# A change to a kernel

A Trainium2 kernel in raw Bass. Each change is traced through the code before it is run; then its result is given, and at the end why.

## The inputs

From the reference program:

~~~python
D_MODEL = 1024
BATCH = 1
SEQ = 512
DEPTH = 1
DEC_BATCH = 8
DEC_SEQ = 1
PAST_LEN = 2048
PAGE_SIZE = 128
RET_HEADS = 4
RET_DK = 128
RET_DV = 128
RET_WIDTH = RET_HEADS * RET_DV
RET_CHUNK = 128
ROPE_BASE = 10000.0
DIFF_HEADS = 4
DIFF_DH = 64
DIFF_DV = 2 * DIFF_DH
DIFF_WIDTH = DIFF_HEADS * DIFF_DV
DIFF_SCALE = DIFF_DH ** -0.5
Q_BLOCK = 128
MIX_WIDTH = RET_WIDTH + DIFF_WIDTH
IN_SIZES = (RET_HEADS * RET_DK, RET_HEADS * RET_DK, RET_WIDTH, RET_WIDTH,
            DIFF_HEADS * 2 * DIFF_DH, DIFF_HEADS * 2 * DIFF_DH, DIFF_WIDTH)
IN_WIDTH = sum(IN_SIZES)
IN_SPLITS = tuple(int(v) for v in np.cumsum(IN_SIZES)[:-1])
N_BUCKETS = 32
MAX_DISTANCE = 128
MEM_LEN = 256
MEM_HEADS = 4
MEM_DH = D_MODEL // MEM_HEADS
PEER_HEADS = 8
N_KEYS = 128
N_EXPERTS = N_KEYS * N_KEYS
PEER_TOPK = 16
PEER_DQ = 256
PEER_DHALF = PEER_DQ // 2
PEER_BLOCK = 128
PEER_V_SCALE = 0.2
EPS = 1e-6
NEG_INF = -1e30
kernel_name = "hybrid_retention_diffattn_peer_step"
~~~

The reference program's inputs, by name, type and shape:

~~~text
x_prompt: float32 [1, 512, 1024]
x_sample: float32 [8, 1, 1024]
mem_prompt: float32 [1, 256, 1024]
cache_diff_k: float32 [1, 160, 128, 4, 2, 64]
cache_diff_v: float32 [1, 160, 128, 4, 128]
page_table: int32 [8, 16]
state_ret: float32 [1, 8, 4, 128, 128]
cache_mem_k: float32 [1, 8, 256, 4, 256]
cache_mem_v: float32 [1, 8, 256, 4, 256]
g_mix: float32 [1, 1024]
w_in: float32 [1, 1024, 3584]
w_out: float32 [1, 1024, 1024]
lam_q1: float32 [1, 64]
lam_k1: float32 [1, 64]
lam_q2: float32 [1, 64]
lam_k2: float32 [1, 64]
rel_bias: float32 [32, 4]
g_cross: float32 [1, 1024]
g_mem: float32 [1, 1024]
w_mq: float32 [1, 1024, 1024]
w_mk: float32 [1, 1024, 1024]
w_mv: float32 [1, 1024, 1024]
w_mo: float32 [1, 1024, 1024]
g_ffn: float32 [1, 1024]
w_pq: float32 [1, 1024, 2048]
sub_keys: float32 [1, 8, 2, 128, 128]
peer_u: float32 [1, 16384, 1024]
peer_v: float32 [1, 16384, 1024]
g_final: float32 [1024]
~~~

## The kernel

This version passes the check below. Parts that the changes do not touch are left out, as marked.

~~~python
from contextlib import ExitStack
import math
import numpy as np
import concourse.bass as bass
from concourse import mybir
F32 = mybir.dt.float32
U32 = mybir.dt.uint32
I32 = mybir.dt.int32
ALU = mybir.AluOpType
ACT = mybir.ActivationFunctionType
AX = mybir.AxisListType
P = 128
D = 1024
KD = D // P
SEQ = 512
NBLK = SEQ // P
DB = 8
NB = NBLK + 1
SMP = NBLK
ROWS = [P] * NBLK + [DB]
# ... lines 21 to 31 left out
GRP = PAGES // PPG
# ... lines 33 to 35 left out
NEG = -1e30
# ... lines 37 to 39 left out
PH = 8
NSUB = 2 * PH
NK = 128
# ... lines 43 to 56 left out
CW = _o
def shape_constants():
# ... lines 59 to 112 left out
    past[0, 5] = 1.0
    put("past", past, NBUCKET)
    put("even", hc % 2 == 0, HC)
    put("odd", hc % 2 == 1, HC)
# ... lines 117 to 123 stand in the diff
for _n, _w in LAYOUT:
    BASE[_n] = _o
    _o += _w
SBW = _o
KEYS_AHEAD = 16
RING = 3
PSUM_TURN, PSUM_JOB = 0, 4
GROUPS = ([0], list(range(1, NB)))
WTILES = ([("w_in", 512 * c, k) for c, k in ((4, "dq"), (5, "dk"), (6, "dv"))]
# ... lines 133 to 137 left out
JOBS = [(t, u) for t, (_, _, k) in enumerate(WTILES) if k[0:2] != "pq"
# ... lines 139 to 151 left out
def first_tile(kind):
    return next(t for t, w in enumerate(WTILES) if w[2] == kind)
def tile_no(kind, b, g=0):
    return TILES.index((kind, b, g))
# ... lines 156 to 176 stand in the diff
          y_prompt, y_sample, new_k_p, new_v_p, state_p, mk_p, mv_p, new_k_s, new_v_s, state_s):
    weights = {"w_mk": w_mk, "w_mv": w_mv, "w_in": w_in, "w_out": w_out, "w_mq": w_mq, "w_mo": w_mo, "w_pq": w_pq}
    with ExitStack() as ctx:
        A = ctx.enter_context(nc.sbuf_tensor("arena", [P, SBW], F32))
        PS = ctx.enter_context(nc.psum_tensor("ps", [P, 8, 512], F32))
        s = {n: ctx.enter_context(nc.semaphore(n)) for n in SEMS}
        def at(region, off, n):
            return A[:, BASE[region] + off:BASE[region] + off + n]
        def const(name):
            return at("const", CO[name][0], CO[name][1])
# ... lines 187 to 193 stand in the diff
        sel = const("sel").rearrange("p (b m) -> p b m", b=DB)
        mask8 = const("mask8").rearrange("p (b j) -> p b j", b=DB)
        dmask = const("dmask").rearrange("p (b j) -> p b j", b=DB)
        XTM = at("xtm", 0, 8 * 256).rearrange("p (k t) -> p k t", k=KD)
        XT = at("xt", 0, 8 * 520).rearrange("p (k t) -> p k t", k=KD)
        W = [at("w", 4096 * i, 4096).rearrange("p (k n) -> p k n", k=KD) for i in range(2)]
        G = at("g", 0, 1024)
        GM = at("t", 0, 1024)
        XN = [at("t", 2048 + 1024 * i, 1024) for i in range(2)]
        X0 = at("r1", 0, 7 * 1024).rearrange("p (u d) -> p u d", u=7)
        DQT = at("r1", 0, H * TOK).rearrange("p (h t) -> p h t", h=H)
        DKT = at("r1", 2560, H * TOK).rearrange("p (h t) -> p h t", h=H)
        HR = at("r1", 0, NB * D).rearrange("p (b d) -> p b d", b=NB)
        DV = at("r2", 0, 2560).rearrange("p (b d) -> p b d", b=NB)
        RK = at("r2", 2560, 2560).rearrange("p (b d) -> p b d", b=NB)
        RG = at("r2", 5120, 2560).rearrange("p (b d) -> p b d", b=NB)
        QR = at("r2", 0, NB * D).rearrange("p (b d) -> p b d", b=NB)
        DIF = at("r3", 0, 2560).rearrange("p (b d) -> p b d", b=NB)
        MSTAGE = [at("r2", 2560 + 512 * i, 512) for i in range(4)]
        SLOT = [at("ring", 2048 * i, 2048) for i in range(RING)]
        S = at("s", 0, 1024)
        TOE = at("toe", 0, 2048).rearrange("p (h c) -> p h c", h=H)
        DVS = at("dvs", 0, 512)
# ... lines 217 to 221 left out
        RSC = at("t", 1024, 512)
        STATE = at("t", 1536, 512)
        ROT_A, ROT_B = at("t", 2048, 512), at("t", 2560, 512)
        KEXP = [at("t", 2048 + 512 * i, 512) for i in range(2)]
# ... lines 226 to 233 stand in the diff
        pt_f, kv_idx = small(32), small(32)
        nmx, zsum = small(4), small(4)
        bias_s = small(24).rearrange("p (j h) -> p j h", j=6)
        sself, sself_e = small(HC), small(DB * HC).rearrange("p (b c) -> p b c", b=DB)
        sself_m = small(DB * HC).rearrange("p (b c) -> p b c", b=DB)
        colmax, mcol = small(64), small(1)
        esum = small(DB * HC).rearrange("p (b c) -> p b c", b=DB)
        rz, coef = small(DB), small(1)
        cl = small(DB * DB).rearrange("p (b j) -> p b j", b=DB)
        hss = small(NB * 8).rearrange("p (b h) -> p b h", b=NB)
        mdiag = small(64)
        TABB = at("t", 1024, 512).rearrange("p (h m) -> p h m", h=H)
        PTAB = at("t", 1536, DB * PAGES)
        LROW = at("ring", 0, H * TL).rearrange("p (h c) -> p h c", h=H)
# ... lines 248 to 265 left out
        for g, blocks in enumerate(GROUPS):
# ... lines 267 to 274 left out
        def w_arrived(eng, t):
            eng.wait_ge((s["w_loaded0"], s["w_loaded1"])[t % 2], 16 * (t // 2 + 1))
        tile_in = (s["tile_in0"], s["tile_in1"], s["tile_in2"])
# ... lines 278 to 283 left out
        MKT = at("ring", 2048, 2048).rearrange("p (k m) -> p k m", k=KD)
# ... lines 285 to 290 left out
        cneg, csum = small(2 * H), small(2 * H)
        ccol, cesum = at("s", 128, DB * H), at("s", 160, DB * H)
        cmd = at("s", 192, DB * H)
        cmx = at("s", 224, 1)
        crz = at("s", 232, DB)
        ccl = at("s", 240, DB * DB).rearrange("p (b j) -> p b j", b=DB)
        SKR = at("t", 0, 2048).rearrange("p (x d) -> p x d", x=NSUB)
# ... lines 298 to 303 stand in the diff
        HOT = at("t", 512, 512)
        BV, BI = at("t", 1024, TOPK), at("t", 1040, TOPK)
        AF, CF, AU, CU = (at("t", 1056 + TOPK * i, TOPK) for i in range(4))
        TIF, GAC = at("t", 1120, 2 * TOPK), at("t", 1152, 2 * TOPK)
        bsum, bmax = at("t", 1184, PH), at("t", 1192, PH)
        SELECT_LINKS = 12
        IDX = at("const", CW - NB * NSEL, NB * NSEL).rearrange("p (b k) -> p b k", b=NB)
# ... lines 311 to 316 left out
        dots, gl, WCH = small(CHUNK), small(CHUNK), small(CHUNK)
        ICH = [small(CHUNK) for _ in range(2)]
# ... lines 319 to 325 left out
        mtile_in = (s["mtile_in0"], s["mtile_in1"])
# ... lines 327 to 339 left out
        assert sum(n for _, n in PLACES) == HALF_STEPS
        block = ctx.enter_context(nc.Block())
        @block.sync
        def _(sp):
# ... lines 344 to 379 left out
                            sp.wait_ge(*((s["tile_used_dve"], DB * GRP + bb + 1) if before == "mk" else (s["cpv_done"], bb + 1)))
# ... lines 381 to 383 left out
                            sp.wait_ge(s["tile_used_pe"], DB * (GRP + 1))
# ... lines 385 to 391 left out
                        sp.wait_ge(s["rqp_ready"], NSUB * int(before[2]) + 4 * (t - 1 - first_tile(before)))
# ... lines 393 to 406 left out
        def _(pool):
# ... lines 408 to 411 left out
                    pool.wait_ge(s["tile_used_dve"] if dve else s["tile_used_pe"], c)
# ... lines 413 to 458 left out
        def _(act):
            steps = [0]
            def link(ins):
                steps[0] += 1
                ins.then_inc(s["astep"], 1)
                act.wait_ge(s["astep"], steps[0])
            def sumsq(stage, rows_of, junk):
                if stage == 0:
                    act.wait_ge(s["ss_cleared"], 1)
                last = None
                for u, r, src in rows_of:
                    last = act.activation(junk[0:r, :], src, ACT.Square, accum_out=ss[stage][0:r, u:u + 1])
                    if u < rows_of[-1][0]:
                        link(last)
                last.then_inc(s["sumsq_done"], 1)
                act.wait_ge(s["inv_done"], stage + 1)
                act.activation(rstd[stage], rstd[stage], ACT.Sqrt).then_inc(s["rstd_done"], 1)
# ... lines 476 to 509 left out
            def take_extra(j):
# ... lines 511 to 514 left out
                name, c0, _ = WTILES[t]
# ... lines 516 to 533 left out
            for st in range(NBLK * H + 1):
# ... lines 535 to 544 left out
                if st >= 1:
                    q = st - 1
                    n = P * (q // H + 1)
                    act.wait_ge(s["wmat_turned"], q + 1)
                    if q >= 2:
                        act.wait_ge(s["av_done"], q - 1)
                    act.copy(WT[q % 2][:, 0:n], PS[:, 6, 0:n]).then_inc(s["wT_ready"], 1)
                    if q % H == H - 1:
                        act.wait_ge(s["av_done"], q + 1)
                        act.copy(DIF[:, q // H, :], PS[:, 7, :]).then_inc(s["dif_taken"], 1)
            act.wait_ge(s["rowsT_done"], 3 * NB)
            for b in range(NB):
                take(first_job("rv") + b, DV[0:ROWS[b], b, :])
            act.wait_ge(s["s_scored"], 1)
            act.activation(S, S, ACT.Exp).then_inc(s["sexp_done"], 1)
            act.wait_ge(s["sarg_ready"], 1)
            act.activation(sself_e[0:DB], sself_e[0:DB], ACT.Exp).then_inc(s["sexp_done"], 1)
            for b in range(DB):
                n = tile_no("st", b)
                act.wait_ge(s["ns_ready"], b + 1)
                act.dma_start(state_s[0, b].rearrange("h d e -> d h e"),
                              SLOT[n % RING][:, 0:512].rearrange("p (h e) -> p h e", h=H)).then_inc(ns_stored[n % RING], 16)
            act.wait_ge(s["ret_state"], NBLK)
            act.dma_start(state_p[0, 0].rearrange("h d e -> d h e"), STATE.rearrange("p (h e) -> p h e", h=H)
                          ).then_inc(s["state_stored"], 16)
            for n, (b0, b1) in enumerate(((0, NBLK), (SMP, NB))):
                act.wait_ge(s["hsq_ready"], n + 1)
                act.activation(hss[:, b0:b1, :], hss[:, b0:b1, :], ACT.Sqrt).then_inc(s["hrstd_done"], 1)
                for b in range(b0, b1):
                    xt_block(N_MIX + b, b)
            junk = PS[:, 6:8, :].rearrange("p a c -> p (a c)")
            def h_rows(blocks):
                return [(b, ROWS[b], HR[0:ROWS[b], b, :]) for b in blocks]
            def peer_half_steps(g, place):
                for n in half_steps_at(place) if g else ():
# ... lines 580 to 585 stand in the diff
            for g, blocks in enumerate(GROUPS):
                prompt = [b for b in blocks if b != SMP]
                for i in range(2 * len(blocks)):
                    peer_half_steps(g, ("mix", i))
                act.wait_ge(s["job_taken_dve"], taken_by(first_job(f"mq{g}") - 1)[1])
                sumsq(1 + 2 * g, h_rows(blocks), junk)
                peer_half_steps(g, ("turned keys", 0))
                for b in blocks:
                    xt_block(N_EV["cross", b], b)
                for i, j in enumerate(j for j in range(len(JOBS)) if job_kind(j) == f"mq{g}"):
                    t, b = JOBS[j]
                    c0 = WTILES[t][1]
                    take(j, QR[0:ROWS[b], b, c0:c0 + 512])
# ... lines 599 to 601 left out
                for st in prompt + [prompt[-1] + 1]:
                    if st in prompt:
                        act.wait_ge(s["cmax_ready"], st + 1)
                        if st >= 2:
                            act.wait_ge(s["ce_turned"], st - 1)
# ... lines 607 to 610 left out
                        last.then_inc(s["cexp_done"], 1)
                    if st > prompt[0]:
                        q = st - 1
                        act.wait_ge(s["ce_turned"], q + 1)
                        if q >= 2:
                            act.wait_ge(s["co_ready"], q - 1)
                        act.copy(CET[q % 2], PS[:, 4:6, :].rearrange("p a c -> p (a c)")).then_inc(s["ceT_ready"], 1)
                    peer_half_steps(g, ("cross", st))
                if g:
                    for b in range(DB):
                        peer_half_steps(g, ("mk", b))
                    act.wait_ge(s["cs_scored"], 1)
                    act.activation(CS, CS, ACT.Exp, scale=MSCALE).then_inc(s["csexp_done"], 1)
                    for b in range(DB):
                        peer_half_steps(g, ("mv", b))
                for b in blocks:
                    xt_block(N_EV["o", b], b)
                for i in range(2 * len(blocks)):
                    peer_half_steps(g, ("mo", i))
                act.wait_ge(s["job_taken_dve"], taken_by(max(j for j in range(len(JOBS)) if job_kind(j) == f"mo{g}"))[1])
                sumsq(2 + 2 * g, h_rows(blocks), junk)
                for b in blocks:
                    xt_block(N_EV["ffn", b], b)
                peer_half_steps(g, ("ffn", 0))
                peer_half_steps(g, ("ffn", 1))
                tokens = sum(ROWS[b] for b in blocks)
                for x in range(NSUB):
                    act.wait_ge(s["rqp_ready"], NSUB * g + x + 1)
# ... lines 639 to 646 stand in the diff
                act.activation(gl, dots, ACT.Gelu).then_inc(s["gelu_done"], 1)
                act.wait_ge(s["weight_ready"], c + (NCH * blk + 1))
                for k in range(CHUNK):
                    act.wait_ge(s["v_used"], c * CHUNK + (CHUNK * NCH * blk + k + 1))
                    act.activation(DIAG[k], ident, ACT.Copy, scale=WCH[:, k:k + 1]).then_inc(s["diag_ready"], 1)
            with act.Fori(0, PH) as h:
                act.wait_ge(s["sarg_ready"], h + 3)
                act.activation(GE, GH, ACT.Exp, accum_out=gsum).then_inc(s["sexp_done"], 1)
                for half in range(2):
                    chunk(1, h * 2 + half)
            gate_exp(2)
            for blk in range(2, NBLK):
# ... lines 659 to 668 stand in the diff
            def link(ins):
                steps[0] += 1
                ins.then_inc(s["vstep"], 1)
                dve.wait_ge(s["vstep"], steps[0])
            def tt(out, a, b, op):
                return dve.tensor_tensor(out, a, b, op)
            def invert(stage):
                dve.wait_ge(s["sumsq_done"], stage + 1)
                link(dve.tensor_scalar(rstd[stage], ss[stage], 1.0 / D, EPS, ALU.mult, ALU.add))
                dve.reciprocal(rstd[stage], rstd[stage]).then_inc(s["inv_done"], 1)
                dve.wait_ge(s["rstd_done"], stage + 1)
            def normed(stage, u, r, src, gain, dst):
                return dve.scalar_tensor_tensor(out=dst[0:r, :], in0=src, scalar=rstd[stage][0:r, u:u + 1],
                                                in1=gain[0:r, :], op0=ALU.mult, op1=ALU.mult)
            for x in ss:
                dve.memset(x, 1.0)
            dve.memset(hss[:, :, :], 1.0).then_inc(s["ss_cleared"], 1)
            dve.wait_ge(s["ss_cleared"], 1)
            invert(0)
            dve.wait_ge(s["gains_loaded"], 16)
            for u in range(7):
                if u >= 2:
                    dve.wait_ge(s["turned"], u - 1)
                r = DB if u == 6 else P
                normed(0, u, r, X0[0:r, u, :], GM if u < NMEM else G, XN[u % 2]).then_inc(s["xn_ready"], 1)
            dve.wait_ge(s["const_loaded"], 16)
            dve.wait_ge(s["small_loaded"], 16 * 6)
# ... lines 696 to 700 left out
            dve.tensor_copy(kv_idx.bitcast(U32), pt_f).then_inc(s["kvidx_ready"], 1)
# ... lines 702 to 706 left out
            dve.tensor_reduce(lsum, lv[:, :, 0, :], AX.X, ALU.add).then_inc(s["lam_sums"], 1)
# ... lines 708 to 712 left out
            dve.tensor_copy(bias_s, PS[:, 7, 0:24].rearrange("p (j h) -> p j h", j=6)).then_inc(s["past_ready"], 1)
# ... lines 714 to 727 left out
                                  SLOT[n % RING].rearrange("p (x d) -> p x d", d=DH), AX.X, ALU.add).then_inc(s["tile_used_dve"], 1)
            keys = [(b, g) for b in range(DB) for g in range(GRP)]
            dve.wait_ge(s["job_taken_act"], taken_by(first_job("dq") + SMP)[1])
            dve.tensor_copy(SRQ[0:DB, :], RK[0:DB, SMP, :]).then_inc(s["sq_saved"], 1)
# ... lines 732 to 739 left out
            dve.tensor_copy(DVS[0:DB, :], DV[0:DB, SMP, :]).then_inc(s["srow_saved"], 1)
# ... lines 741 to 753 left out
                    dve.tensor_reduce(nmx[:, z], SC[st % 2][:, :, 0:n], AX.X, ALU.max, negate=True).then_inc(s["nmax_ready"], 1)
# ... lines 755 to 766 left out
            def rotary(j, dst, tq):
# ... lines 768 to 770 left out
                src = PS[0:r, PSUM_JOB + j % 2, :].rearrange("p (x d) -> p x d", d=64)
# ... lines 772 to 799 left out
            for g in range(GRP):
                for j in range(TPR):
                    src = bias_s[:, j if g == GRP - 1 else 4, :].unsqueeze(2).broadcast_to([P, H, 2])
# ... lines 803 to 824 left out
            dve.tensor_scalar(mdiag[0:64, :], ident[0:64, 0:64], mcol[0:64, :], None, ALU.mult).then_inc(s["maxdiag_ready"], 1)
# ... lines 826 to 832 left out
            dve.tensor_reduce(esum, S4.rearrange("p b x c -> p b c x"), AX.X, ALU.add).then_inc(s["esum_ready"], 1)
# ... lines 834 to 859 left out
            dve.wait_ge(s["tile_used_pe"], DB)
            dve.tensor_copy(RK[0:DB, SMP, :], PS[0:DB, 7, :]).then_inc(s["ret_rows"], 1)
# ... lines 862 to 875 left out
                    dve.tensor_copy(STATE, PS[:, 3, :]).then_inc(s["ret_state"], 1)
# ... lines 877 to 903 left out
            for b in range(DB):
                dve.wait_ge(s["pv_done"], b + 1)
                if b == 0:
                    dve.wait_ge(s["tile_used_pe"], DB)
                if b >= 2:
                    dve.wait_ge(s["dif_row_ready"], b - 1)
                tt(OM[b % 2][0:HC, :], PS[0:HC, 4 + b % 2, :], const("hmask")[0:HC, :], ALU.mult).then_inc(s["om_ready"], 1)
            dve.wait_ge(s["dif_row_ready"], DB)
            link(dve.tensor_copy(DIF[0:DB, SMP, :], PS[0:DB, 6, :]))
            head_norm(SMP, NB, (at("t", 2048, 512), at("t", 2560, 512)))
            def residual(kind, g):
                for i, j in enumerate(j for j in range(len(JOBS)) if job_kind(j) == kind + str(g)):
                    t, b = JOBS[j]
                    c0, r = WTILES[t][1], ROWS[b]
                    dve.wait_ge(s["job_ready"], j + 1)
                    tt(HR[0:r, b, c0:c0 + 512], HR[0:r, b, c0:c0 + 512], PS[0:r, PSUM_JOB + j % 2, :], ALU.add
                       ).then_inc(s["job_taken_dve"], 1)
                    peer_half_steps(g, (kind, i))
            def peer_half_steps(g, place):
                for n in half_steps_at(place) if g else ():
                    c = n // 2
                    if n % 2 == 0:
                        for k in range(CHUNK):
                            dve.wait_ge(uv_in[0][k], 16 * (c + 1))
                            dve.tensor_tensor_reduce(VSLOT[k], VSLOT[k], QR[:, 0, :], 1.0, 0.0, ALU.mult, ALU.add,
                                                     dots[:, k:k + 1]).then_inc(s["u_used"], 1)
                    else:
                        dve.wait_ge(s["gelu_done"], c + 1)
                        tt(WCH, gl, GATE[:, 0, CHUNK * c:CHUNK * c + CHUNK], ALU.mult).then_inc(s["weight_ready"], 1)
                        dve.wait_ge(s["weight_ready"], c + 1)
                        for k in range(CHUNK):
                            dve.wait_ge(uv_in[1][k], 16 * (c + 1))
# ... lines 936 to 946 stand in the diff
            def select_head(order, b, h):
                r, k = ROWS[b], [0]
                def slink(ins, alone=False):
                    k[0] += 1
                    steps, before = (s["head_steps"], 0) if order == 1 else (s["select_steps"], order - (order > 1))
# ... lines 952 to 956 left out
                cand, work = CAND[0:r], CAND2[0:r]
                slink(tt(cand.rearrange("p (a c) -> p a c", a=TOPK), v1.unsqueeze(2).broadcast_to([r, TOPK, TOPK]),
                         v2.unsqueeze(1).broadcast_to([r, TOPK, TOPK]), ALU.add), alone=True)
                bv, bi = BV[0:r], BI[0:r].bitcast(U32)
# ... lines 961 to 996 left out
            for g, blocks in enumerate(GROUPS):
                prompt = [b for b in blocks if b != SMP]
# ... lines 999 to 1001 left out
                    dve.tensor_copy(MKT[:, 2 * e:2 * e + 2, :].rearrange("p k m -> p (k m)"), PS[:, e, :]).then_inc(s["mkT_done"], 1)
# ... lines 1003 to 1017 left out
                        dve.tensor_scalar(cneg[:, z], cneg[:, z], MSCALE, None, ALU.mult).then_inc(s["cmax_ready"], 1)
# ... lines 1019 to 1027 left out
                if g:
# ... lines 1029 to 1035 left out
                                          ).then_inc(s["tile_used_dve"], 1)
                        peer_half_steps(g, ("mk", b))
                    dve.wait_ge(s["tile_used_dve"], DB * GRP + DB)
                    dve.tensor_reduce(ccol.rearrange("p (b h) -> p b h", b=DB), CS4.rearrange("p b j h -> p b h j"), AX.X, ALU.max
                                      ).then_inc(s["ccolmax_ready"], 1)
                    dve.wait_ge(s["ccolmax_turned"], 1)
                    link(dve.tensor_reduce(cmx[0:32, :], PS[0:32, 4, 0:P], AX.X, ALU.max))
                    dve.tensor_scalar(cmd[0:32, :], ident[0:32, 0:32], cmx[0:32, :], None, ALU.mult).then_inc(s["cmaxdiag_ready"], 1)
                    dve.wait_ge(s["cmaxbc_ready"], 1)
                    tt(CS4, CS4, PS[:, 5, 0:32].rearrange("p (b h) -> p b h", b=DB).unsqueeze(2).broadcast_to([P, DB, NMEM, H]),
                       ALU.subtract).then_inc(s["cs_scored"], 1)
                    dve.wait_ge(s["csexp_done"], 1)
                    dve.tensor_reduce(cesum.rearrange("p (b h) -> p b h", b=DB), CS4.rearrange("p b j h -> p b h j"), AX.X, ALU.add
                                      ).then_inc(s["cesum_ready"], 1)
                    dve.wait_ge(s["cz_ready"], 1)
                    link(dve.reciprocal(crz[0:H, :], PS[0:H, 4, 0:DB]))
                    tt(ccl[0:H], mask8[0:H], crz[0:H, :].unsqueeze(2).broadcast_to([H, DB, DB]), ALU.mult).then_inc(s["ccoef_ready"], 1)
                    for b in range(DB):
                        dve.wait_ge(s["cpv_done"], b + 1)
                        if b >= 2:
                            dve.wait_ge(s["crow_ready"], b - 1)
                        tt(COM[b % 2][0:H, :], PS[0:H, 2 * (b % 2):2 * (b % 2) + 2, :].rearrange("p a c -> p (a c)"),
                           const("hmask4")[0:H, :], ALU.mult).then_inc(s["com_ready"], 1)
                        peer_half_steps(g, ("mv", b))
                    dve.wait_ge(s["crow_ready"], DB)
                    dve.tensor_copy(QR[0:DB, SMP, :], PS[0:DB, 6:8, :].rearrange("p a c -> p (a c)")).then_inc(s["crow_ready"], 1)
                residual("mo", g)
                invert(2 + 2 * g)
                dve.wait_ge(s["gains_loaded"], 16 * (3 + 2 * g))
                dve.wait_ge(s["turned"], N_EV["ffn", blocks[0]])
                for b in blocks:
                    normed(2 + 2 * g, b, ROWS[b], HR[0:ROWS[b], b, :], G, QR[:, b, :]).then_inc(s["xn_ready"], 1)
                peer_half_steps(g, ("ffn", 0))
                for e in range(0 if g else 4):
                    dve.wait_ge(s["sk_turned"], e + 1)
                    dve.tensor_copy(SKT[:, 4 * e:4 * e + 4, :].rearrange("p x k -> p (x k)"), PS[:, e, :]).then_inc(s["skT_done"], 1)
                peer_half_steps(g, ("ffn", 1))
# ... lines 1073 to 1095 stand in the diff
                        select_head(0, 0, x // 2)
                    peer_half_steps(g, ("router", x))
                if g:
                    dve.wait_ge(s["rs_taken"], 2 * NSUB)
                    select_head(1, 1, 0)
                else:
                    gates(0, 0)
                if g == 0:
                    dve.memset(mcol[0:1, :], 0.0).then_inc(s["u_used"], CHUNK)
                    dve.memset(coef[0:1, :], 0.0).then_inc(s["v_used"], CHUNK)
            def add_expert_rows(b):
                banks = 6 if b == SMP else 2 * (b % 2)
                r = ROWS[b]
                dve.wait_ge(s["v_used"], CHUNK * (NCH * min(b + 1, NBLK) + 1 + (b == SMP)))
                tt(HR[0:r, b, :], HR[0:r, b, :], PS[0:r, banks:banks + 2, :].rearrange("p a c -> p (a c)"), ALU.add
                   ).then_inc(s["y_ready"], 1)
            def dot_products(blk, c, h2):
                for k in range(CHUNK):
                    dve.wait_ge(uv_in[0][k], h2 * 32 + 16 * (NCH * blk + c + 1))
                    dve.tensor_tensor_reduce(WSLOT[k], WSLOT[k], QR[:, blk, :], 1.0, 0.0, ALU.mult, ALU.add,
                                             dots[:, k:k + 1]).then_inc(s["u_used"], 1)
            def weights_wanted(blk, c, h2):
                dve.wait_ge(s["gelu_done"], h2 * 2 + (NCH * blk + c + 1))
                dve.wait_ge(s["v_used"], h2 * (2 * CHUNK) + CHUNK * (NCH * blk + c + 1))
            def head_of_block_1(h, last=False):
                top = GATE[:, 1, bass.ds(h * TOPK, 1)].broadcast_to([P, TOPK])
                tt(GH, GATE[:, 1, bass.ds(h * TOPK, TOPK)], top, ALU.subtract).then_inc(s["sarg_ready"], 1)
                dot_products(1, 0, h)
                dve.wait_ge(s["sexp_done"], h + 4)
                dve.nop(nofuse=True)
                dve.reciprocal(rgate, gsum).then_inc(s["head_gate"], 1)
                dve.wait_ge(s["head_gate"], h + 1)
                dve.nop(nofuse=True)
                for half in range(2):
# ... lines 1130 to 1132 left out
                    dve.scalar_tensor_tensor(out=WCH, in0=GE[:, CHUNK * half:CHUNK * half + CHUNK], scalar=rgate, in1=gl,
                                             op0=ALU.mult, op1=ALU.mult).then_inc(s["weight_ready"], 1)
                    if half == 0 and not last:
                        select_head(1, 1, h + 1)
                select_head(2, 2, h)
            with dve.Fori(0, PH - 1) as h:
# ... lines 1139 to 1145 stand in the diff
                        weights_wanted(blk, half, h)
                        tt(WCH, gl, GATE[:, blk, bass.ds(h * (2 * CHUNK) + half * CHUNK, CHUNK)], ALU.mult).then_inc(s["weight_ready"], 1)
# ... lines 1148 to 1153 stand in the diff
            dve.wait_ge(s["sel_ready"], NB)
            for b in range(DB):
                dve.wait_ge(uv_in[0][b], 16 * (NCH * NBLK + 1))
                dve.wait_ge(s["xb_ready"], b + 1)
                x = PS[:, 4 + 2 * (b % 2):6 + 2 * (b % 2), :].rearrange("p a c -> p (a c)")
                dve.tensor_tensor_reduce(WSLOT[b], WSLOT[b], x, 1.0, 0.0, ALU.mult, ALU.add, sdot[:, b:b + 1]).then_inc(s["u_used"], 1)
            add_expert_rows(NBLK - 1)
            dve.wait_ge(s["gelu_done"], NCH * NBLK + 1)
# ... lines 1162 to 1171 stand in the diff
                if n >= 2:
                    pe.wait_ge(s["xt_done"], n - 1)
                tb = turn_banks(n)
                for k, c in enumerate(chunks):
                    last = pe.transpose(tb[:, P * k:P * k + r], c, ident[0:r, 0:r])
                last.then_inc(s["turned"], 1)
            def pieces(row, r):
                return [row[0:r, P * k:P * k + P] for k in range(row.shape[-1] // P)]
            pe.wait_ge(s["ident_loaded"], 16)
            for n in range(TURN):
                pe.wait_ge(s["xn_ready"], n + 1)
                r = DB if n == 6 else P
                turn(n, pieces(XN[n % 2], r), r)
            pe.wait_ge(s["const_loaded"], 16)
            pe.wait_ge(s["past_ready"], 1)
            for h in range(H):
                if h:
                    pe.wait_ge(s["line_row"], h)
                    pe.wait_ge(s["line_cols"], h)
                pe.matmul(PS[:, 6, :], TABB[0:NBUCKET + 1, h, :], const("line")[0:NBUCKET + 1, 0:512], start=True, stop=True)
                pe.matmul(PS[:, 7, 0:TL - 512], TABB[0:NBUCKET + 1, h, :], const("line")[0:NBUCKET + 1, 512:TL],
                          start=True, stop=True).then_inc(s["line_ps"], 1)
            pe.wait_ge(s["line_row"], H)
# ... lines 1195 to 1197 left out
            last.then_inc(s["past_ps"], 1)
            pe.wait_ge(s["xt_done"], TURN)
            def job(j):
                t, u = JOBS[j]
                r = P if job_kind(j) == "mem" else ROWS[u]
                xt = XTM if job_kind(j) == "mem" else XT
# ... lines 1204 to 1227 left out
                    pe.wait_ge(s["tile_used_dve"], GRP * (b - 1))
# ... lines 1229 to 1294 left out
            pe.wait_ge(s["tile_used_dve"], GRP * DB)
# ... lines 1296 to 1315 left out
                last.then_inc(s["tile_used_pe"], 1)
# ... lines 1317 to 1356 left out
                    last.then_inc(s["tile_used_pe"], 1)
# ... lines 1358 to 1367 left out
            for g, blocks in enumerate(GROUPS):
                prompt = [b for b in blocks if b != SMP]
# ... lines 1370 to 1420 left out
                if g:
                    for b in range(DB):
                        if b >= 2:
                            pe.wait_ge(s["tile_used_dve"], DB * GRP + b - 1)
# ... lines 1425 to 1446 left out
                    for b in range(DB):
                        if b >= 2:
                            pe.wait_ge(s["com_ready"], b - 1)
# ... lines 1450 to 1454 left out
                        last.then_inc(s["cpv_done"], 1)
# ... lines 1456 to 1458 left out
                for b in blocks:
                    if b < NBLK:
                        pe.wait_ge(s["co_taken"], b + 1)
                    else:
                        pe.wait_ge(s["crow_ready"], DB + 1)
# ... lines 1464 to 1466 left out
                for i, b in enumerate(blocks):
                    pe.wait_ge(s["xn_ready"], TURN + (2 + len(blocks) if g else 1) + i + 1)
                    turn(N_EV["ffn", b], pieces(QR[:, b, :], ROWS[b]), ROWS[b])
                xt_ready(N_EV["ffn", blocks[-1]] + 1)
                if g == 0:
                    pe.wait_ge(s["sk_loaded"], 16)
                    for e in range(4):
                        for k in range(4):
                            last = pe.transpose(PS[:, e, P * k:P * k + P], SKR[:, 4 * e + k, :], ident)
                        last.then_inc(s["sk_turned"], 1)
                    pe.wait_ge(s["skT_done"], 4)
                tokens, first = sum(ROWS[b] for b in blocks), P * blocks[0]
                def router_scores(x):
# ... lines 1480 to 1485 stand in the diff
                                         QPT[x % 2][:, P * b - first:P * b - first + r], SKT[:, x, :], start=True, stop=True)
                    last.then_inc(s["rs_ready"], 1)
                for x in range(NSUB):
                    t = first_tile(f"pq{g}") + x // 4
                    w_arrived(pe, t)
                    if x >= 2:
                        pe.wait_ge(s["rqp_taken"], NSUB * g + x - 1)
# ... lines 1493 to 1495 left out
                    last.then_inc(s["rqp_ready"], 1)
                    if x >= 1:
                        router_scores(x - 1)
                router_scores(NSUB - 1)
            def open_group(bank, r):
                for i in range(2):
                    last = pe.matmul(PS[0:r, bank + i, :], zeros[:, 0:r], const("decayT"), start=True, stop=False, skip_group_check=True)
                return last
            for blk in range(1, NBLK):
                bank = 2 * (blk % 2)
                if blk > 2:
# ... lines 1507 to 1512 stand in the diff
                        pe.wait_ge(uv_in[1][k], c * 16 + 16 * (NCH * blk + 1))
                        pe.wait_ge(s["diag_ready"], c * CHUNK + (CHUNK * NCH * (blk - 1) + k + 1))
                        for i in range(2):
                            last = pe.matmul(PS[:, bank + i, :], DIAG[k], VSLOT[k][:, 512 * i:512 * i + 512], start=False,
                                             stop=False, skip_group_check=True)
                        last.then_inc(s["v_used"], 1)
            pe.wait_ge(s["sel_ready"], NB - 1)
            pe.transpose(PS[:, 4, 0:DB], sidx_row[0:DB, :], ident[0:DB, 0:DB])
            pe.transpose(PS[:, 4, P:P + DB], GATE[0:DB, SMP, :], ident[0:DB, 0:DB]).then_inc(s["sidx_turned"], 1)
            pe.wait_ge(s["sel_ready"], NB)
            for b in range(DB):
                if b >= 2:
                    pe.wait_ge(s["u_used"], CHUNK * (NCH * NBLK + 1) + b - 1)
# ... lines 1526 to 1528 left out
                last.then_inc(s["xb_ready"], 1)
            pe.wait_ge(s["u_used"], CHUNK * (NCH * NBLK + 2))
            open_group(6, DB)
            pe.wait_ge(s["smp_w"], 1)
            for b in range(DB):
                pe.wait_ge(uv_in[1][b], 16 * (NCH * NBLK + 1))
# ... lines 1535 to 1537 left out
                last.then_inc(s["v_used"], 1)
# ... lines 1539 to 1560 left out
~~~

## The check

Each version is built for the chip and then run in the instruction-level simulator with its race detector on. The run must end, and the outputs must be finite and agree with the reference within bounds. A version can fail by a data race, a semaphore race, a deadlock, NaN or inf, wrong values, a read of memory that it has not written, or a refusal by the build. The simulator fills memory that was never written with NaN and refuses most reads of bytes that still belong to an earlier tile. The race detector takes semaphore waits and drains, with what follows from them, as order. Queue order serves between TensorE's matmuls and transposes, except in the row-tile case below; on another engine it does not order a compute instruction's write after an earlier compute instruction's read, whatever the distance. It also counts as data races, when nothing orders them, two engines on one PSUM bank and 32-partition quadrant, reads included; two matmuls from different row tiles of one tiling mode into one bank and quadrant; and two Pool instructions in which different Q7 cores both read or both write the same 16 partitions, the cores being counted from each operand's start partition. A wait on an engine's compute instruction covers its earlier compute instructions. Most reads of SBUF or PSUM bytes last written under another tensor's name are refused, padding included.

## Change 1, to the kernel above

~~~diff
--- before.py
+++ after.py
@@ -117,7 +117,7 @@
     put("part32", p % 32)
     put("iota16", np.broadcast_to(np.arange(TOPK)[None], (P, TOPK)))
     return c
-LAYOUT = [("const", CW), ("misc", 1088), ("dvs", 1024), ("xtm", 8 * 256), ("xt", 8 * 520), ("w", 2 * 4096), ("r1", 5120), ("r2", 7680),
+LAYOUT = [("const", CW), ("misc", 1104), ("dvs", 1024), ("xtm", 8 * 256), ("xt", 8 * 520), ("w", 2 * 4096), ("r1", 5120), ("r2", 7680),
           ("r3", 2560), ("ring", 3 * 2048), ("s", 1104), ("toe", 2048), ("g", 1024), ("t", 4096)]
 BASE = {}
 _o = 0
@@ -156,21 +156,21 @@
 def tile_used(n):
     dve = TILES[n][0] in TILE_BY_DVE
     return dve, sum((TILES[i][0] in TILE_BY_DVE) == dve for i in range(n + 1))
-SEMS = """head_steps head_gate mtile_in0 mtile_in1 ident_loaded sq_saved const_loaded small_loaded mem_loaded x_loaded
-        gains_loaded w_loaded0 w_loaded1 tile_in0 tile_in1 tile_in2 tile_used_dve tile_used_pe ss_cleared sumsq_done
-        inv_done rstd_done xn_ready turned xt_done job_ready job_taken_dve job_taken_act vstep astep mem_stored0
-        mem_stored1 mem_stored2 mem_stored3 new_kv_stored lam_sums lam_exp lam_ready line_cols line_ps line_row
-        line_stored toe_loaded past_ps past_ready kvidx_ready rows_turned rowsT_done scores_ready sc_biased
-        nmax_ready exp_done w_ready wmat_turned wT_ready av_done dif_taken srow_saved qb_ready s_scored colmax_ready
-        colmax_turned maxdiag_ready maxbc_ready sarg_ready sexp_done esum_ready z_ready coef_ready pv_done om_ready
-        dif_row_ready rqd_ready ret_scores ret_sc_ready ret_out ret_state ret_rows rqm_ready kexp_ready outer_ready
-        ns_ready ns_stored0 ns_stored1 ns_stored2 state_stored hsq_ready hrstd_done mix_ready x_again done_stored
-        final_ready mkr_loaded mkr_turned mkT_done mv_loaded cs_ready cmax_ready cexp_done ce_turned ceT_ready
-        co_ready co_taken cqb_ready cs_scored ccolmax_ready ccolmax_turned cmaxdiag_ready cmaxbc_ready csexp_done
-        cesum_ready cz_ready ccoef_ready cpv_done com_ready crow_ready sk_loaded sk_turned skT_done rqp_ready
-        rqp_taken rs_ready rs_taken sel_ready sidx_turned xb_ready gelu_done weight_ready diag_ready y_ready u_in0
-        u_in1 u_in2 u_in3 u_in4 u_in5 u_in6 u_in7 v_in0 v_in1 v_in2 v_in3 v_in4 v_in5 v_in6 v_in7 u_used v_used
-        idx_copied smp_w select_steps""".split()
+SEMS = """smp_scores_taken head_steps head_gate mtile_in0 mtile_in1 ident_loaded sq_saved const_loaded small_loaded
+        mem_loaded x_loaded gains_loaded w_loaded0 w_loaded1 tile_in0 tile_in1 tile_in2 tile_used_dve tile_used_pe
+        ss_cleared sumsq_done inv_done rstd_done xn_ready turned xt_done job_ready job_taken_dve job_taken_act vstep
+        astep mem_stored0 mem_stored1 mem_stored2 mem_stored3 new_kv_stored lam_sums lam_exp lam_ready line_cols
+        line_ps line_row line_stored toe_loaded past_ps past_ready kvidx_ready rows_turned rowsT_done scores_ready
+        sc_biased nmax_ready exp_done w_ready wmat_turned wT_ready av_done dif_taken srow_saved qb_ready s_scored
+        colmax_ready colmax_turned maxdiag_ready maxbc_ready sarg_ready sexp_done esum_ready z_ready coef_ready
+        pv_done om_ready dif_row_ready rqd_ready ret_scores ret_sc_ready ret_out ret_state ret_rows rqm_ready
+        kexp_ready outer_ready ns_ready ns_stored0 ns_stored1 ns_stored2 state_stored hsq_ready hrstd_done mix_ready
+        x_again done_stored final_ready mkr_loaded mkr_turned mkT_done mv_loaded cs_ready cmax_ready cexp_done
+        ce_turned ceT_ready co_ready co_taken cqb_ready cs_scored ccolmax_ready ccolmax_turned cmaxdiag_ready
+        cmaxbc_ready csexp_done cesum_ready cz_ready ccoef_ready cpv_done com_ready crow_ready sk_loaded sk_turned
+        skT_done rqp_ready rqp_taken rs_ready rs_taken sel_ready sidx_turned xb_ready gelu_done weight_ready
+        diag_ready y_ready u_in0 u_in1 u_in2 u_in3 u_in4 u_in5 u_in6 u_in7 v_in0 v_in1 v_in2 v_in3 v_in4 v_in5 v_in6
+        v_in7 u_used v_used idx_copied smp_w select_steps""".split()
 def build(nc, x_prompt, x_sample, mem_prompt, cache_diff_k, cache_diff_v, page_table, state_ret, cache_mem_k,
           cache_mem_v, g_mix, w_in, w_out, lam_q1, lam_k1, lam_q2, lam_k2, rel_bias, g_cross, g_mem, w_mq, w_mk,
           w_mv, w_mo, g_ffn, w_pq, sub_keys, peer_u, peer_v, g_final, consts, line_dram,
@@ -187,7 +187,7 @@
         small_used = [0]
         def small(n):
             small_used[0] += n
-            assert small_used[0] <= 1088
+            assert small_used[0] <= 1104
             return at("misc", small_used[0] - n, n)
         ident, ones, zeros = const("ident"), const("ones"), const("zeros")
         rot = const("rot").rearrange("p (b t d) -> p b t d", b=NB, t=4)
@@ -226,8 +226,8 @@
         RQM = at("t", 3072, H * DB * DB).rearrange("p (h b j) -> p h b j", h=H, b=DB)
         OM = [at("t", 3072 + 512 * i, 512) for i in range(2)]
         SQ = [at("t", 2048 * i, 2048) for i in range(2)]
-        ss = [small(8) for _ in range(6)]
-        rstd = [small(8) for _ in range(6)]
+        ss = [small(8) for _ in range(7)]
+        rstd = [small(8) for _ in range(7)]
         lamv = small(256)
         lsum, lexp, nlam = small(2), small(2), small(1)
         tab = small(H)
@@ -298,6 +298,9 @@
         SKT = at("toe", 0, 2048).rearrange("p (x k) -> p x k", x=NSUB)
         QPT = [at("t", 2048 + TOK * i, TOK) for i in range(2)]
         WORK = at("t", 3200, NB * NK).rearrange("p (b k) -> p b k", b=NB)
+        SSC = at("ring", 0, NSUB * NK)
+        SWORK = [at("t", 3200 + NK * i, NK) for i in range(4)]
+        JUNK = at("ring", 0, 1024)
         TV = at("r2", 5120, NB * NSUB * TOPK).rearrange("p (b x k) -> p b x k", b=NB, x=NSUB)
         TI = at("r2", 6400, NB * NSUB * TOPK).rearrange("p (b x k) -> p b x k", b=NB, x=NSUB)
         CAND, CAND2 = at("t", 0, 256), at("t", 256, 256)
@@ -580,6 +583,9 @@
                     if n % 2:
                         act.wait_ge(s["u_used"], CHUNK * (n // 2 + 2))
                         act.activation(gl, dots, ACT.Gelu).then_inc(s["gelu_done"], 1)
+            def keep_sample_scores(x):
+                act.wait_ge(s["rs_ready"], NSUB + x + 1)
+                act.copy(SSC[0:DB, NK * x:NK * x + NK], PS[0:DB, 2 * (x % 2) + 1, 0:NK]).then_inc(s["smp_scores_taken"], 1)
             def gate_exp(b):
                 act.wait_ge(s["sarg_ready"], 2 + b + (PH - 1 if b > 1 else 0))
                 act.activation(GATE[0:ROWS[b], b, :], GATE[0:ROWS[b], b, :], ACT.Exp).then_inc(s["sexp_done"], 1)
@@ -639,8 +645,12 @@
                     if NSUB * g + x >= 2:
                         act.wait_ge(s["rs_ready"], NSUB * g + x - 1)
                     act.copy(QPT[x % 2][:, 0:tokens], PS[:, 4 + x % 2, 0:tokens]).then_inc(s["rqp_taken"], 1)
+                    if g and x:
+                        keep_sample_scores(x - 1)
                     peer_half_steps(g, ("router", x))
-                if g == 0:
+                if g:
+                    keep_sample_scores(NSUB - 1)
+                else:
                     gate_exp(0)
             def chunk(blk, c):
                 act.wait_ge(s["u_used"], c * CHUNK + CHUNK * (NCH * blk + 2))
@@ -659,10 +669,12 @@
                 with act.Fori(0, NCH) as c:
                     chunk(blk, c)
                 gate_exp(blk + 1)
+            act.wait_ge(s["y_ready"], NBLK - 2)
+            sumsq(5, h_rows(range(NBLK - 1)), JUNK)
             act.wait_ge(s["u_used"], CHUNK * (NCH * NBLK + 2))
             act.activation(sgl, sdot, ACT.Gelu).then_inc(s["gelu_done"], 1)
             act.wait_ge(s["y_ready"], NB - 1)
-            sumsq(5, h_rows(range(NB)), junk)
+            sumsq(6, h_rows((NBLK - 1, SMP)), JUNK)
         @block.vector
         def _(dve):
             steps = [0]
@@ -936,11 +948,24 @@
                             dve.wait_ge(s["v_used"], CHUNK * (c + 1) + k)
                             dve.scalar_tensor_tensor(out=HR[:, 0, :], in0=VSLOT[k], scalar=WCH[:, k:k + 1], in1=HR[:, 0, :],
                                                      op0=ALU.mult, op1=ALU.add).then_inc(s["v_used"], 1)
-            def scores_of(x, b):
-                r = ROWS[b]
-                if b == SMP:
-                    return PS[0:r, 2 * (x % 2) + 1, 0:NK]
-                return PS[0:r, 2 * (x % 2), NK * b:NK * b + NK]
+            def top16(step, v, i, src, work):
+                if step == 0:
+                    return dve.max(v[:, 0:8], src), True
+                if step == 1:
+                    return dve.max_index(i[:, 0:8], v[:, 0:8], src), False
+                if step == 2:
+                    return dve.match_replace(work, v[:, 0:8], src, NEG), True
+                if step == 3:
+                    return dve.max(v[:, 8:16], work), True
+                return dve.max_index(i[:, 8:16], v[:, 8:16], work), False
+            def sample_top16(xs):
+                for x0 in range(xs[0], xs[-1] + 1, 4):
+                    for step in range(5):
+                        for x in range(x0, x0 + 4):
+                            last, read = top16(step, TV[0:DB, SMP, x, :], TI[0:DB, SMP, x, :].bitcast(U32),
+                                               SSC[0:DB, NK * x:NK * x + NK], SWORK[x % 4][0:DB, :])
+                        if read or step == 4:
+                            link(last)
             TVF = TV.rearrange("p b x k -> p b (x k)")
             TIFB = TI.rearrange("p b x k -> p b (x k)")
             chain = [0]
@@ -1073,23 +1098,12 @@
                 for x in range(NSUB):
                     dve.wait_ge(s["rs_ready"], NSUB * g + x + 1)
                     for step in range(5):
-                        for b in blocks:
-                            r = ROWS[b]
-                            src, work = scores_of(x, b), WORK[0:r, b, :]
-                            v, i = TV[0:r, b, x, :], TI[0:r, b, x, :].bitcast(U32)
-                            if step == 0:
-                                last = dve.max(v[:, 0:8], src)
-                            elif step == 1:
-                                last = dve.max_index(i[:, 0:8], v[:, 0:8], src)
-                            elif step == 2:
-                                last = dve.match_replace(work, v[:, 0:8], src, NEG)
-                            elif step == 3:
-                                last = dve.max(v[:, 8:16], work)
-                            else:
-                                last = dve.max_index(i[:, 8:16], v[:, 8:16], work)
+                        for b in prompt:
+                            last, read = top16(step, TV[:, b, x, :], TI[:, b, x, :].bitcast(U32),
+                                               PS[:, 2 * (x % 2), NK * b:NK * b + NK], WORK[:, b, :])
                         if step == 4:
                             last.then_inc(s["rs_taken"], 1)
-                        elif step != 1:
+                        elif read:
                             link(last)
                     if g == 0 and x % 2:
                         dve.wait_ge(s["rs_taken"], x + 1)
@@ -1139,7 +1153,12 @@
                 head_of_block_1(h)
             head_of_block_1(PH - 1, last=True)
             gates(2, 2)
+            dve.wait_ge(s["smp_scores_taken"], NSUB)
             for blk in range(2, NBLK):
+                if blk == 2:
+                    sample_top16(range(0, NSUB // 2))
+                else:
+                    sample_top16(range(NSUB // 2, NSUB))
                 with dve.Fori(0, PH) as h:
                     for half in range(NCH // PH):
                         dot_products(blk, half, h)
@@ -1148,6 +1167,12 @@
                     select_head(blk + 1, blk + 1, h)
                 gates(blk + 1, blk + 1)
                 add_expert_rows(blk - 1)
+            def final_norm(stage, blocks):
+                invert(stage)
+                dve.wait_ge(s["gains_loaded"], 96)
+                for b in blocks:
+                    normed(stage, b, ROWS[b], HR[0:ROWS[b], b, :], G, QR[:, b, :]).then_inc(s["final_ready"], 1)
+            final_norm(5, range(NBLK - 1))
             dve.wait_ge(s["sidx_turned"], 1)
             dve.tensor_copy(SIDX.bitcast(U32), PS[:, 4, 0:DB])
             dve.tensor_copy(SGATE, PS[:, 4, P:P + DB]).then_inc(s["sel_ready"], 1)
@@ -1162,10 +1187,7 @@
             link(tt(sgl, sgl, SGATE, ALU.mult))
             tt(SWM, mask8, sgl.unsqueeze(2).broadcast_to([P, DB, DB]), ALU.mult).then_inc(s["smp_w"], 1)
             add_expert_rows(SMP)
-            invert(5)
-            dve.wait_ge(s["gains_loaded"], 96)
-            for b in range(NB):
-                normed(5, b, ROWS[b], HR[0:ROWS[b], b, :], G, QR[:, b, :]).then_inc(s["final_ready"], 1)
+            final_norm(6, (NBLK - 1, SMP))
         @block.tensor
         def _(pe):
             def turn(n, chunks, r):
@@ -1480,6 +1502,8 @@
                     pe.wait_ge(s["rqp_taken"], NSUB * g + x + 1)
                     if NSUB * g + x >= 2:
                         pe.wait_ge(s["rs_taken"], NSUB * g + x - 1)
+                    if g and x >= 2:
+                        pe.wait_ge(s["smp_scores_taken"], x - 1)
                     for b in blocks:
                         r = ROWS[b]
                         last = pe.matmul(PS[0:r, 2 * (x % 2) + (b == SMP), (0 if b == SMP else NK * b):(NK if b == SMP else NK * b + NK)],
@@ -1507,6 +1531,7 @@
                     pe.wait_ge(s["y_ready"], blk - 2)
                 else:
                     pe.wait_ge(s["rs_taken"], 2 * NSUB)
+                    pe.wait_ge(s["smp_scores_taken"], NSUB)
                 open_group(bank, P)
                 with pe.Fori(0, NCH) as c:
                     for k in range(CHUNK):
~~~

### Trace

1. Hunks in order.
- `LAYOUT`, `small`: misc grows 1088 to 1104.
- `SEMS`: adds `smp_scores_taken`.
- `ss`, `rstd`: seven stages.
- New views: `SSC` (ring 0:2048), `JUNK` (ring 0:1024), `SWORK[i]` (t 3200+128i).
- ACT: `keep_sample_scores` copies `PS[0:DB, 2*(x%2)+1, 0:NK]` into `SSC`, called in the router loop for g=1.
- ACT tail: `sumsq(5)` over blocks 0..2, `sumsq(6)` over blocks 3 and SMP, both writing `JUNK`.
- DVE: `scores_of` goes; `top16`, `sample_top16` come; the router loop covers `prompt` only.
- DVE: wait `smp_scores_taken >= 16`, `sample_top16` before the blk 2 and blk 3 loops.
- DVE: `final_norm(5)` before `sidx_turned`, `final_norm(6)` at the end.
- PE: two new waits on `smp_scores_taken`.

2. Space. Two more `small(8)` give 16 floats, matching 1104 − 1088. `ss[6]` is set by `for x in ss: dve.memset`. All views lie in the one tensor `arena`.

3. PSUM banks 1 and 3. PE `router_scores(x)` writes the sample scores to bank 2(x%2)+1, then increments `rs_ready` to 16+x+1. ACT waits for that value before its copy. PE rewrites the bank at x+2 after `smp_scores_taken >= x+1`: for x=2 it waits 1, for x=15 it waits 14 (copy 13, bank 3). `open_group(2)` writes banks 2 and 3 after 16. DVE reads only banks 0 and 2 in this loop, so no pair shares a bank. For blk 2, `open_group(0)` follows the same wait again.

4. Deadlock in the router loop? ACT trip x: copy QPT(x), then wait `rs_ready >= 16+x` for scores x−1. PE issues `rqp_ready` for x, then `router_scores(x-1)`, which needs `rqp_taken >= 16+x` (ACT trip x−1), `rs_taken` for x−3 and `smp_scores_taken >= x-2` (copy x−3, ACT trip x−2). All are earlier. ACT's `peer_half_steps(("router", x))` now comes after scores x−1, which need only DVE's trip x−3. DVE's trip x needs scores x, hence ACT's QPT copy x, which precedes the new wait. No cycle forms.

5. `SSC` writes against earlier ring users. Slot 0 held tiles read by DVE and PE. ACT's copies follow `rs_ready` and `rqp_ready` from PE, which follow `xn_ready` from DVE's ffn norm, so both readers are covered. `VSLOT` is live at that time; its definition is left out, as is `WSLOT`'s.

6. `sample_top16` on DVE. It reads `SSC` after `smp_scores_taken >= 16`. Step 0 is linked; step 1 writes `i` and is unlinked; step 2 writes `SWORK` and is linked, which covers step 1; steps 3 and 4 are linked. For x0=4 the `SWORK` rewrite follows the step-4 link. `WORK` readers were covered by `dve.wait_ge(s["rs_taken"], 2 * NSUB)`. t 3200..3712 is clear of `CAND`, `HOT` and `BV`..`bmax`. The links sit outside `Fori`, so the `vstep` counts stay static. Outside these calls, `TV[:, SMP]` is first read by `select_head(4, 4, h)` in the blk 3 loop, after both calls.

7. `JUNK` over `SSC`. ACT waits `y_ready >= 2`. `add_expert_rows(1)` runs after the blk 2 loop and `add_expert_rows(2)` after the blk 3 loop. PE's `pe.wait_ge(s["y_ready"], blk - 2)` at blk 3 waits for 1 to free banks 2 and 3 of block 1, so value 1 means block 1 and value 2 means block 2. That increment follows the last `SSC` read, which closes the overwrite. The final values are 3 for block 3 and 4 for SMP, matching `NB - 1`.

8. HR blocks 0..2 read by `sumsq(5)`. Block 0 is finished by DVE half steps, and blocks 1 and 2 by `add_expert_rows`, all at or before `y_ready` 2. Inside `sumsq`, `u < rows_of[-1][0]` links u=0,1 for stage 5 and u=3 for stage 6. Stage 6 writes `JUNK` after `act.wait_ge(s["inv_done"], 6)`, which follows `sumsq_done` 6. Counts are `sumsq_done`, `inv_done` and `rstd_done` at 6 and then 7. Unused columns hold 1.0, so the results stay finite.

9. Deadlock in the tail? ACT reaches `sumsq(5)` after `gate_exp(4)`, which DVE's `gates(4, 4)` triggers. `add_expert_rows(2)` waits `v_used >= CHUNK*(3*NCH+1)`, met by PE's blk 2 loop. DVE's `invert(5)` then waits only on ACT. Nothing cyclic appears.

10. `final_norm(5)` writes `QR[:, 0:3, :]` earlier than before. Who still reads those bytes? `dot_products` reads `QR[:, blk, :]` on DVE itself, and on that queue order alone does not place a write after a read. The order comes from `invert(5)`: it waits `sumsq_done`, which follows `y_ready` 2, a later DVE instruction than every such read, and its `link` covers them too. PE's transposes of QR finished before `rs_ready`. The `xb` matmuls for the sample come later; their lines are left out, and their product `x` is the per-sample row, block SMP of QR, which stage 5 leaves alone. Stage 6 writes it after `add_expert_rows(SMP)`, as in the old position. `TV` and `TI` start at r2 5120, past QR.

11. `G`. `gains_loaded >= 96` is now awaited earlier. Its load replaces the ffn gain, last read in the g=1 norm; the issuing lines are left out. `final_ready` still counts blocks 0,1,2,3,4 in order, so the store waits keep their meaning.

12. Moved junk. `junk` in PSUM banks 6 and 7 is no longer written in the tail. `open_group(6)` still waits on `u_used`, and no wait left with the old call. `JUNK` at stage 5 is written while block 3's expert gathers and PE's `VSLOT` reads may be in flight. If those slots lay at ring 0:1024 this would race; the printed lines do not place them there.

13. Removed waits. The old router loop ordered the sample bank reads through `rs_taken`; `smp_scores_taken` takes that role in step 3. `select_head(1, 1, 0)` still waits `rs_taken >= 32`. The operands are legal: an ACT fp32 copy from PSUM to SBUF, and DVE `max`, `max_index` and `match_replace` on SBUF at partition 0.

14. Weighing. No printed line gives a race, a miscount or a cycle. The riskiest new access is ACT's `JUNK` write over `SSC` in `sumsq(5)`, closed by `act.wait_ge(s["y_ready"], NBLK - 2)`. Next comes the early QR write, closed by the waits in `invert(5)`. The remaining doubt is the unprinted placement of the gather slots in the ring. The forecast is a pass.

Verdict before the run: it passes the check (chance of passing: 66 in 100).

### Result

The version passed the check.

## Why change 1 passed

A near version failed with a data race:

~~~text
PsumBankConflict: PSUM bank conflict (core 0): PE WRITE(ps) and the earlier Activation READ(ps) both use PSUM bank 3, partitions 0-31, and nothing orders them: the earlier instruction is Activation instruction #280 and engine PE is only synchronized with Activation instructions through #278.
Prior Instruction I-2039 : ACT TensorCopy wait:S[rs_ready]>=32 out=[dt.float32@arena_set+40623:[[53119, 8], [1, 128]]] in=[dt.float32@ps_set+1536:[[4096, 8], [1, 128]]]  update:S[smp_scores_taken]++1
[cut]
~~~

From that version to this one:

~~~diff
--- before.py
+++ after.py
@@ -1532,4 +1532,5 @@
                 else:
                     pe.wait_ge(s["rs_taken"], 2 * NSUB)
+                    pe.wait_ge(s["smp_scores_taken"], NSUB)
                 open_group(bank, P)
                 with pe.Fori(0, NCH) as c:
~~~

The change hands the read of the sample scores in PSUM banks 1 and 3 from DVE to ACT. `rs_taken` used to cover that read; now it counts only DVE's reads of banks 0 and 2. The spot that the near version tests is PE's reuse of bank 3 after the router: for blk 1, `bank = 2 * (blk % 2)` is 2, and `open_group(bank, P)` writes banks 2 and 3. The last copy, `keep_sample_scores(NSUB - 1)`, has x=15: it waits `rs_ready >= 32` and reads bank 2·1+1 = 3. `pe.wait_ge(s["smp_scores_taken"], NSUB)` puts PE's write behind all 16 copies.

The near version lacks that line. Its message names I-2039, the ACT copy with `wait:S[rs_ready]>=32` from bank 3; the PE instruction is cut from the message, but in the printed code the next PE write to bank 3 after `router_scores(15)` is the second matmul of `open_group`. Without the line, PE's latest `smp_scores_taken` wait is 14, in `router_scores(15)`, which covers copies 0 to 13.

The deciding rule: two engines must not use one PSUM bank and 32-partition quadrant without order. The message states it, and the Trainium skill, "PSUM — Partial Sum Buffer", says such an overlap raises `PSUM_COLLISION` and gives readers wrong data. Neither version was run on a chip.

The trace in hindsight. Step 3 decided it: "`open_group(2)` writes banks 2 and 3 after 16" names the wait whose absence fails the near version. One slip stands in step 10: only `TV` starts at r2 5120, while `TI` starts at 6400, which is still past QR. The pass settles, for the simulator only, the doubt of steps 5, 12 and 14: `SSC` and `JUNK` do not race with `VSLOT` or `WSLOT`. Steps 5 and 12 rested on those left-out definitions, step 10 on the left-out `xb` matmuls (its "block SMP of QR" is a guess), step 11 on the left-out gain load and store waits. Step 14 ranked the `JUNK` write as riskiest; the near run tests only the wait for bank 3, so it neither confirms nor refutes that ranking.

To carry over. When the read of a PSUM bank moves to another engine, list every later access by other engines to that bank and quadrant, here TensorE's writes, including the first one after the loop, and check that each is ordered after the new reader's last read of that bank, by a wait on its count, its own or an earlier one, or by what follows from other waits and drains.
